# A change to a kernel

A Trainium2 kernel in Tile for eight cores. Each change is traced through the code before it is run; then its result is given, and at the end why.

## The inputs

From the reference program:

~~~python
D_MODEL = 2048
BATCH = 1
SEQ = 256
DEPTH = 2
N_MIXERS = 2
N_A_LAYERS = (DEPTH + 1) // 2
N_B_LAYERS = DEPTH // 2
DA_HEAD_DIM = 128
DA_HEADS = D_MODEL // (2 * DA_HEAD_DIM)
SW_HEAD_DIM = 64
SW_HEADS = D_MODEL // SW_HEAD_DIM
SW_KV_HEADS = SW_HEADS // 8
SW_GROUP = SW_HEADS // SW_KV_HEADS
SW_QKV_WIDTH = (SW_HEADS + 2 * SW_KV_HEADS) * SW_HEAD_DIM
WINDOW = 128
Q_BLOCK = 128
D_FF = 4 * D_MODEL
ROPE_THETA = 10000.0
LN_EPS = 1e-5
ALPHA = (2 * DEPTH) ** 0.25
BETA = (8 * DEPTH) ** -0.25
N_MOD = 6
kernel_name = "hybrid_diffattn_swa_sink_deepnorm_adaln"
_drawn_inputs = setup_float32
def setup_float32(seed: int = 0) -> dict:
    key = jax.random.key(0)
    ks = jax.random.split(key, 24)
    f32 = jnp.float32
    def nrm(k, shape, s):
        return jax.random.normal(k, shape, f32) * s
    D = D_MODEL
    return {
        "x": nrm(ks[0], (BATCH, SEQ, D), 1.0),
        "c": nrm(ks[1], (BATCH, D), 1.0),
        "w_ada": nrm(ks[2], (DEPTH, D, N_MOD * D), 0.2 * D ** -0.5),
        "b_ada": nrm(ks[3], (DEPTH, N_MOD * D), 0.02),
        "ln_mix_g": 1.0 + nrm(ks[4], (DEPTH, D), 0.02),
        "ln_mix_b": nrm(ks[5], (DEPTH, D), 0.02),
        "ln_mlp_g": 1.0 + nrm(ks[6], (DEPTH, D), 0.02),
        "ln_mlp_b": nrm(ks[7], (DEPTH, D), 0.02),
        "w_up": nrm(ks[8], (DEPTH, D, D_FF), D ** -0.5),
        "w_down": nrm(ks[9], (DEPTH, D_FF, D), BETA * D_FF ** -0.5),
        "a_w_qkv": nrm(ks[10], (N_A_LAYERS, D, 3 * D), D ** -0.5),
        "a_w_o": nrm(ks[11], (N_A_LAYERS, D, D), BETA * D ** -0.5),
        "a_lambda_q1": nrm(ks[12], (N_A_LAYERS, DA_HEAD_DIM), 0.1),
        "a_lambda_k1": nrm(ks[13], (N_A_LAYERS, DA_HEAD_DIM), 0.1),
        "a_lambda_q2": nrm(ks[14], (N_A_LAYERS, DA_HEAD_DIM), 0.1),
        "a_lambda_k2": nrm(ks[15], (N_A_LAYERS, DA_HEAD_DIM), 0.1),
        "a_subln_g": 1.0 + nrm(ks[16], (N_A_LAYERS, 2 * DA_HEAD_DIM), 0.02),
        "b_w_qkv": nrm(ks[17], (N_B_LAYERS, D, SW_QKV_WIDTH), D ** -0.5),
        "b_b_qkv": nrm(ks[18], (N_B_LAYERS, SW_QKV_WIDTH), 0.02),
        "b_sinks": nrm(ks[19], (N_B_LAYERS, SW_HEADS), 0.5),
        "b_w_o": nrm(ks[20], (N_B_LAYERS, D, D), BETA * D ** -0.5),
        "b_b_o": nrm(ks[21], (N_B_LAYERS, D), 0.02),
    }
def setup_float32(seed=0):
    import zlib
    import numpy as np
    out = dict(_drawn_inputs(seed))
    spreads = {}
    factors = {'a_lambda_q2': 3.091,
     'a_lambda_k2': 3.1,
     'a_subln_g': 22.42,
     'b_b_qkv': 7.227,
     'b_sinks': 8.0,
     'b_b_o': 3.819}
    for name, (base, spread) in spreads.items():
        noise = np.random.default_rng([zlib.crc32(name.encode()), seed]).standard_normal(out[name].shape)
        drawn = base * np.exp(spread * noise) if base else spread * noise
        out[name] = __import__('jax').numpy.asarray(drawn.astype(out[name].dtype))
    for name, factor in factors.items():
        out[name] = (out[name] * factor).astype(out[name].dtype)
    return out
def setup_inputs():
    return {k: jnp.asarray(v).astype(jnp.bfloat16) for k, v in setup_float32(0).items()}
~~~

## The kernel

This version passes the check below. Parts that the changes do not touch are left out, as marked.

~~~python
import math
import numpy as np
import ml_dtypes
from concourse import mybir, bass
F32 = mybir.dt.float32
BF = mybir.dt.bfloat16
ALU = mybir.AluOpType
ACT = mybir.ActivationFunctionType
AX = mybir.AxisListType.X
EPS = 1e-5
ALPHA = 4.0 ** 0.25
D = 2048
NEG = -1e30
GROUPS = [list(range(8))]
E8 = ("core_a", "core_b", "hbm")
def input_shard_spec():
    col3 = (None, None, E8)
    return {
        "w_up": col3,
        "w_down": (None, E8, None),
        "a_w_o": col3,
        "b_w_o": col3,
        "ln_mix_g": (None, E8),
        "ln_mix_b": (None, E8),
        "b_b_o": (None, E8),
        "b_sinks": (None, E8),
    }
def _tables():
    t = np.arange(256, dtype=np.float64)
    def rope(dim):
        inv = 1.0 / (10000.0 ** (np.arange(0, dim, 2, dtype=np.float64) / dim))
        ang = inv[:, None] * t[None, :]
        c, s = np.cos(ang), np.sin(ang)
        return np.concatenate([c, c], 0), np.concatenate([-s, s], 0)
    ca, sa = rope(128)
    cb, sb = rope(64)
    cb, sb = np.tile(cb, (2, 1)), np.tile(sb, (2, 1))
    i = np.arange(128)
    ident = np.eye(128)
    perm_a = np.zeros((128, 128))
    perm_a[(i + 64) % 128, i] = 1
    perm_b = np.zeros((128, 128))
    perm_b[(i // 64) * 64 + (i % 64 + 32) % 64, i] = 1
    dup = np.zeros((128, 128))
    dup[i % 64, i] = 1
    duprot = np.zeros((128, 128))
    duprot[(i % 64 + 32) % 64, i] = 1
    q, k = i[:, None], i[None, :]
    causal = np.where(k <= q, 0.0, NEG)
    prev = np.where(k > q, 0.0, NEG)
    grp = (i[:, None] // 8 == i[None, :] // 8) / D
    sel = np.zeros((128, 128))
    sel[:8] = i[None, :] % 8 == np.arange(8)[:, None]
    return np.concatenate(
        [ident, perm_a, prev, causal, ca, sa, perm_b, dup, duprot, cb / 8, sb / 8, grp, sel], 1
    ).astype(ml_dtypes.bfloat16)
def kernel(tc, ins, outs):
    nc = tc.nc
    x_in = ins["x"]
    out = outs[0]
    table = nc.inline_tensor(_tables())
    NA, NB = 1024, 1920
    NSEM = 40
    SYNC = mybir.DependencyInfo(mybir.DependencyClass.Sync, mybir.DependencyReason.DATA)
    sp = nc.sync.partition_id()
    ap_ = nc.scalar.partition_id()
    with (
        tc.sbuf_pool(name="w", bufs=13) as wp,
        tc.sbuf_pool(name="c", bufs=1) as cp,
        tc.sbuf_pool(name="t", bufs=2) as tp,
        tc.sbuf_pool(name="z", bufs=3) as zp,
        tc.sbuf_pool(name="res", bufs=3) as rp,
        tc.sbuf_pool(name="pay", bufs=1) as payp,
        tc.psum_pool(name="mm", bufs=4) as pm,
        tc.psum_pool(name="ax", bufs=2) as px,
        tc.psum_pool(name="sc", bufs=2) as psc,
        tc.manual_schedule(engines={mybir.EngineType.PE, mybir.EngineType.Pool, mybir.EngineType.DVE, mybir.EngineType.Activation, mybir.EngineType.SP}),
    ):
        crow = cp.tile([16, 128], BF, name="crow")
        nc.scalar.dma_start(out=crow[:], in_=ins["c"][0].rearrange("(k p) -> k p", p=128))
        cst = cp.tile([128, NB], BF, name="cst")
        csu = cp.tile([128, 256], BF, name="csu")
        nc.scalar.dma_start(out=cst[:, 0:128], in_=table[:, 0:128])
        rowa = cp.tile([12, 256], BF, name="rowa")
        nc.scalar.dma_start(out=rowa[:], in_=ins["b_ada"][:, :].rearrange("l (s n) -> (l s) n", s=6)[:, bass.ds(ap_ * 256, 256)])
        nc.scalar.preload_act_table(ACT.Silu)
        xo = cp.tile([128, 2, 256], BF, name="xo")
        nc.sync.dma_start(out=xo[:], in_=x_in[0][:, bass.ds(sp * 256, 256)].rearrange("(h p) d -> p h d", p=128))
        rowb = cp.tile([8, 256], BF, name="rowb")
        rowc = cp.tile([6, 256], BF, name="rowc")
        nc.vector.memset(rowc[:], 0.0)
        row8 = cp.tile([8, 2, 256], BF, name="row8")
        sink = cp.tile([128, 4], BF, name="sink")
        bq = ins["b_b_qkv"][0]
        def small_loads_b():
            for n, nm in enumerate(("a_lambda_q1", "a_lambda_k1", "a_lambda_q2", "a_lambda_k2")):
                nc.gpsimd.dma_start(out=rowb[n // 2:1 + n // 2, 128 * (n % 2):128 * (n % 2) + 128], in_=ins[nm][:, :])
            nc.gpsimd.dma_start(out=rowb[2:3, :], in_=ins["a_subln_g"][:, :])
            for n, nm in enumerate(("ln_mix_g", "ln_mix_b")):
                nc.gpsimd.dma_start(out=rowb[3 + 2 * n:5 + 2 * n, :], in_=ins[nm][:, :])
            nc.gpsimd.dma_start(out=rowb[7:8, :], in_=ins["b_b_o"][:, :])
        def small_loads_c():
            gp = nc.gpsimd.partition_id()
            for n, nm in enumerate(("ln_mlp_g", "ln_mlp_b")):
                nc.gpsimd.dma_start(out=rowc[2 * n:2 + 2 * n, :], in_=ins[nm][:, bass.ds(gp * 256, 256)])
                nc.gpsimd.dma_start(out=row8[:, n, :], in_=ins[nm][1].rearrange("(c n) -> c n", c=8))
            nc.gpsimd.dma_start(out=rowc[4:5, :], in_=bq[bass.ds(gp * 256, 256)].unsqueeze(0))
            nc.gpsimd.dma_start(out=rowc[5:6, 0:64], in_=bq[bass.ds((gp // 2) * 64 + 2048, 64)].unsqueeze(0))
            nc.gpsimd.dma_start(out=rowc[5:6, 64:128], in_=bq[bass.ds((gp // 2) * 64 + 2304, 64)].unsqueeze(0))
            nc.gpsimd.dma_start(out=sink[:], in_=ins["b_sinks"][0].partition_broadcast(128))
        queue = []
        WINDOW = 4
        units = {}
        def throttled(i):
            if len(queue) >= WINDOW:
                tc.add_manual_dep(i.ins, queue[-WINDOW].ins.name, SYNC, reason="throttle")
            queue.append(i)
        W = {}
        def load(srcs, shape, key):
            t = wp.tile([128, 4096], BF, name="wt", tag="w")
            v = t[:].rearrange("p (a b) -> p a b", b=shape)
            part = 1024 // shape
            for a0 in range(4):
                for n, (s, c0, c1) in enumerate(srcs):
                    sl = slice(a0 * part, a0 * part + part)
                    i = nc.sync.dma_start(out=v[:, sl, c0:c1], in_=s[:, sl, :])
                    throttled(i)
                    if n == 0:
                        units[key + (a0,)] = i
            W[key] = v
        def kview(w):
            return w.rearrange("(k p) n -> p k n", p=128)
        def load_ada(l, s):
            v = kview(ins["w_ada"][l])
            load([(v[:, :, bass.ds(sp * 256 + 2048 * s, 256)], 0, 256)], 256, ("ada", l, s))
        load_ada(0, 1)
        load_ada(0, 0)
        aq = kview(ins["a_w_qkv"][0])
        load([(aq[:, :, bass.ds(sp * 256, 256)], 0, 256)], 256, ("qkv0", 0))
        def load_mlp_up(l, tiles=range(4)):
            v = kview(ins["w_up"][l])
            for n in tiles:
                load([(v[:, :, 256 * n:256 * n + 256], 0, 256)], 256, ("up", l, n))
        def load_mlp_down(l):
            v = kview(ins["w_down"][l])
            for n in range(4):
                load([(v[:, :, 512 * n:512 * n + 512], 0, 512)], 512, ("dn", l, n))
        def load_rest():
            load([(aq[:, :, bass.ds(sp * 256 + 2048, 256)], 0, 256)], 256, ("qkv0", 1))
            throttled(nc.sync.dma_start(out=cst[:, 128:NA], in_=table[:, 128:NA]))
            load([(aq[:, :, bass.ds(sp * 256 + 4096, 256)], 0, 256)], 256, ("qkv0", 2))
            load([(kview(ins["a_w_o"][0]), 0, 256)], 256, ("wo", 0))
            load_ada(0, 2)
            load_ada(0, 4)
            load_ada(0, 3)
            load_mlp_up(0)
            load_mlp_down(0)
            throttled(nc.sync.dma_start(out=cst[:, NA:], in_=table[:, NA:NB]))
            load_ada(0, 5)
            load_ada(1, 1)
            load_ada(1, 0)
            bqv = kview(ins["b_w_qkv"][0])
            load([(bqv[:, :, bass.ds((sp // 2) * 64 + 2048, 64)], 0, 64),
                  (bqv[:, :, bass.ds((sp // 2) * 64 + 2304, 64)], 64, 128)], 256, ("kv1",))
            load([(bqv[:, :, bass.ds(sp * 256, 256)], 0, 256)], 256, ("q1",))
            load_ada(1, 2)
            load([(kview(ins["b_w_o"][0]), 0, 256)], 256, ("wo", 1))
            load_ada(1, 4)
            load_mlp_up(1, (0, 1))
            load_ada(1, 3)
            throttled(nc.sync.dma_start(out=csu[:], in_=table[:, NB:NB + 256]))
            load_mlp_up(1, (2, 3))
            load_ada(1, 5)
            load_mlp_down(1)
        ident = cst[:, 0:128]
        perm_a = cst[:, 128:256]
        wmask = cst[:, 256:512]
        causal = cst[:, 384:512]
        tCA, tSA = cst[:, 512:768], cst[:, 768:1024]
        perm_b = cst[:, 1024:1152]
        dup = cst[:, 1152:1280]
        duprot = cst[:, 1280:1408]
        tCB, tSB = cst[:, 1408:1664], cst[:, 1664:1920]
        warm = cp.tile([128, 4], F32, name="warm")
        nc.vector.memset(warm[:], 0.0)
        ones = cp.tile([128, 128], BF, name="ones")
        nc.vector.memset(ones[:], 1.0)
        onesd = cp.tile([128, 2], BF, name="onesd")
        nc.vector.memset(onesd[:], 1.0 / D)
        epst = cp.tile([128, 1], F32, name="epst")
        nc.vector.memset(epst[:], EPS)
        pc = px.tile([128, 1024], BF, name="pc", tag="ax")
        nc.tensor.transpose(pc[:, 0:16], crow[:], ident[0:16, 0:16])
        cact = cp.tile([128, 16], BF, name="cact")
        nc.scalar.activation(cact[:], pc[:, 0:16], ACT.Silu)
        nc.scalar.preload_act_table_set("natural_log_exp_and_others")
        xT = cp.tile([128, 2, 2, 128], BF, name="xT")
        p = pm.tile([128, 2, 2, 128], BF, name="ptx", tag="mm")
        for h in range(2):
            for j in range(2):
                nc.tensor.transpose(p[:, h, j, :], xo[:, h, j * 128:j * 128 + 128], ident)
        nc.vector.tensor_copy(xT[:], p[:])
        pt = px.tile([128, 1024], BF, name="pt", tag="ax")
        for j in range(2):
            nc.tensor.transpose(pt[:, 12 * j:12 * j + 12], rowa[:, 128 * j:128 * j + 128], ident[0:12, 0:12])
        cola = cp.tile([128, 2, 12], F32, name="cola")
        nc.vector.tensor_copy(cola[:].rearrange("p a b -> p (a b)"), pt[:, 0:24])
        def ada_b(l, s):
            return cola[:, :, 6 * l + s]
        mod = {}
        def ada(l, s):
            ada_mm(l, s)()
        def ada_mm(l, s, pool=None):
            w = W["ada", l, s]
            p = pool.tile([128, 512], F32, name="pada", tag="mm") if pool else px.tile([128, 512], F32, name="pada", tag="ax")
            for j in range(2):
                for k in range(16):
                    nc.tensor.matmul(p[:, j:j + 1], w[:, k, 128 * j:128 * j + 128], cact[:, k:k + 1], start=(k == 0), stop=(k == 15))
            def finish():
                m = cp.tile([128, 2], F32, name=f"mod{l}{s}")
                if s in (1, 2, 4, 5):
                    nc.vector.scalar_tensor_tensor(m[:], p[:, 0:2], 1.0, ada_b(l, s), ALU.add, ALU.add)
                else:
                    nc.vector.tensor_tensor(m[:], p[:, 0:2], ada_b(l, s), ALU.add)
                mod[l, s] = m
            return finish
        HOLDS = [
            (("qkv0", 1, 0), ("h", 0, 1)),
            (("up", 0, 0, 0), ("o", 0, 0)),
            (("up", 0, 1, 0), ("o", 0, 1)),
            (("up", 0, 1, 1), ("u", 0, 0)),
            (("up", 0, 2, 1), ("u", 0, 1)),
            (("ada", 1, 0, 2), ("r", 0, 0)),
            (("kv1", 3), ("v", 0, 0)),
            (("up", 1, 0, 0), ("o", 1, 0)),
            (("ada", 1, 3, 0), ("u", 1, 0)),
        ]
        def dest(shape, name, dt=BF):
            return cp.tile(shape, dt, name=name)
        shared = {}
        distinct = []
        for h in range(2):
            bo = dest([128, 8, 256], f"bo{h}")
            wd = 264 if h == 0 else 260
            bu = dest([128, 8, 264], f"bu{h}")
            br = dest([128, 8, 64], f"br{h}")
            shared["h", 0, h] = bu[:, :, 0:256]
            shared["res", 1, h] = br[:]
            for l in range(2):
                shared["o", l, h] = shared["r", l, h] = bo[:]
                shared["f", 1, h, l] = bu[64 * l:64 * l + 64, :, 0:256]
                shared["r", 2, h, l] = bo[:, :, 128 * l:128 * l + 128]
                shared["u", l, h] = shared["v", l, h] = bu[:, :, 0:wd]
                shared["su", l, h] = shared["sv", l, h] = bu[:, :, wd - 4:wd]
            shared["u", 1, h] = bu[:]
            shared["su", 1, h] = bu[:, :, 260:264]
            distinct += [bo, bu, br]
        xwarm = dest([128, 8, 4], "xwarm", F32)
        xgate = dest([128, 8, 2], "xgate", F32)
        shared["warm"], shared["gate"] = xwarm[:], xgate[:]
        distinct += [xwarm, xgate]
        with tc.collective(replica_groups=GROUPS, shared_outs=[t[:] for t in distinct], sems=NSEM) as cc:
            sems = list(cc.sems)
            def send(key, src, **kw):
                d = shared[key]
                s = sems.pop()
                cc.remote_dma_broadcast_einops(d, src, remote_sem=s, **kw)
                cc.wait_inc(s, 16, acquire=[d])
            AG = dict(repeat="R p f -> S p R f")
            A2A = dict(rearrange="R p S f -> S p R f")
            send("warm", warm[:], **AG)
            small_loads_b()
            ev = {}
            ada(0, 1)
            ada(0, 0)
            for h in range(2):
                pay = payp.tile([128, 264], BF, name="payh", tag=f"pay{h}")
                for j in range(2):
                    ev["h", 0, h] = nc.vector.tensor_scalar(pay[:, 128 * j:128 * j + 128], xT[:, h, j, :], mod[0, 1][:, j:j + 1], mod[0, 0][:, j:j + 1], ALU.mult, ALU.add)
                send(("h", 0, h), pay[:, 0:256], **AG)
            load_rest()
            small_loads_c()
            def columns(rows, n, name):
                pt = px.tile([128, 1024], BF, name="pt" + name, tag="ax")
                for j in range(2):
                    nc.tensor.transpose(pt[:, n * j:n * j + n], rows[:, 128 * j:128 * j + 128], ident[0:n, 0:n])
                c = cp.tile([128, 2, n], F32, name="col" + name)
                nc.vector.tensor_copy(c[:].rearrange("p a b -> p (a b)"), pt[:, 0:2 * n])
                return c
            colb = columns(rowb, 8, "b")
            mix_g, mix_b = [[colb[:, :, 3 + 2 * n + l] for l in range(2)] for n in range(2)]
            bo_col = colb[:, :, 7]
            lam_init = 0.8 - 0.6 * math.exp(-0.3 * 0)
            lpf = cp.tile([128, 2], F32, name="lpf")
            onesf = cp.tile([128, 128], F32, name="onesf")
            nc.vector.memset(onesf[:], 1.0)
            nc.vector.tensor_tensor(lpf[:], colb[:, 0, 0:2], colb[:, 1, 0:2], ALU.mult)
            pl = px.tile([128, 512], F32, name="pl", tag="ax")
            nc.tensor.matmul(pl[:, 0:2], onesf[:], lpf[:], start=True, stop=True)
            lex = cp.tile([128, 2], F32, name="lex")
            nc.scalar.activation(lex[:], pl[:, 0:2], ACT.Exp)
            nlam = cp.tile([128, 1], F32, name="nlam")
            nc.vector.tensor_scalar(nlam[:], lex[:, 1:2], lex[:, 0:1], lam_init, ALU.subtract, ALU.subtract)
            gsub = cp.tile([128, 2], F32, name="gsub")
            nc.vector.tensor_scalar(gsub[:], colb[:, :, 2], 1.0 - lam_init, None, ALU.mult)
            res = {}
            qk, vtok, q1, v1, z, st, hid, ab_up = {}, {}, {}, {}, {}, {}, {}, {}
            k0 = cp.tile([128, 2, 256], BF, name="k0")
            scale_a = 128 ** -0.5
            rot0 = {}
            def qkv0(h):
                d = shared["h", 0, h]
                for m in range(2):
                    qs = tp.tile([128, 2, 128], BF, name="qs", tag="qs", bufs=4)
                    p = pm.tile([128, 2, 128], F32, name="pqk", tag="mm")
                    for n in range(2):
                        for k in range(16):
                            nc.tensor.matmul(p[:, n, :], W["qkv0", m][:, k, 128 * n:128 * n + 128], d[:, k // 2, (k % 2) * 128:(k % 2) * 128 + 128], start=(k == 0), stop=(k == 15))
                    nc.scalar.activation(qs[:], p[:], ACT.Copy, scale=scale_a if m == 0 else 1.0)
                    rot0[h, m] = qs
                    yield
                pv = pm.tile([128, 512], F32, name="pv", tag="mm")
                for k in range(16):
                    nc.tensor.matmul(pv[:, 0:256], d[:, k // 2, (k % 2) * 128:(k % 2) * 128 + 128], W["qkv0", 2][:, k, :], start=(k == 0), stop=(k == 15))
                vt = cp.tile([128, 256], BF, name=f"vt{h}")
                nc.scalar.copy(vt[:], pv[:, 0:256])
                vtok[h] = vt
                yield
            def rope0(h, m):
                hs = slice(h * 128, h * 128 + 128)
                qs = rot0[h, m]
                pr = pm.tile([128, 2, 128], F32, name="prot", tag="mm")
                nc.tensor.matmul(pr[:], perm_a, qs[:], start=True, stop=True)
                t1 = tp.tile([128, 2, 128], BF, name="t1", tag=f"t1{m}")
                t2 = tp.tile([128, 2, 128], BF, name="t2", tag=f"t2{m}")
                nc.vector.tensor_tensor(t1[:], qs[:], tCA[:, hs].unsqueeze(1).to_broadcast([128, 2, 128]), ALU.mult)
                nc.vector.tensor_tensor(t2[:], pr[:], tSA[:, hs].unsqueeze(1).to_broadcast([128, 2, 128]), ALU.mult)
                if m == 0:
                    qk[h] = (t1, t2)
                else:
                    nc.vector.tensor_tensor(k0[:, :, hs], t1[:], t2[:], ALU.add)
            def attn0(h):
                nk = h + 1
                ks = slice(0, 128 * nk)
                s = psc.tile([128, 2, 256], F32, name="s", tag="s")
                for c in range(2):
                    for n in range(2):
                        nc.tensor.matmul(s[:, c, ks], qk[h][n][:, c, :], k0[:, c, ks], start=(n == 0), stop=False)
                    nc.tensor.matmul(s[:, c, h * 128:h * 128 + 128], ident, causal, start=False, stop=True)
                mx = tp.tile([128, 2], F32, name="mx")
                nc.vector.tensor_reduce(mx[:], s[:, 0:2, ks], AX, ALU.max, negate=True)
                e = tp.tile([128, 2, 256], BF, name="e", tag="e")
                sm = tp.tile([128, 2], F32, name="sm")
                for c in range(2):
                    nc.scalar.activation(e[:, c, ks], s[:, c, ks], ACT.Exp, bias=mx[:, c:c + 1], accum_out=sm[:, c:c + 1])
                yield
                rc = tp.tile([128, 3], F32, name="rc")
                nc.vector.reciprocal(rc[:, 0:2], sm[:])
                nc.vector.tensor_scalar(rc[:, 2:3], rc[:, 1:2], nlam[:], None, ALU.mult)
                a = tp.tile([128, 256], BF, name="a")
                nc.vector.tensor_scalar(a[:, ks], e[:, 0, ks], rc[:, 0:1], None, ALU.mult)
                nc.vector.scalar_tensor_tensor(a[:, ks], e[:, 1, ks], rc[:, 2:3], a[:, ks], ALU.mult, ALU.add)
                pt_ = px.tile([128, 1024], BF, name="pat", tag="ax")
                for b in range(nk):
                    nc.tensor.transpose(pt_[:, b * 128:b * 128 + 128], a[:, b * 128:b * 128 + 128], ident)
                aT = tp.tile([128, 256], BF, name="aT")
                nc.vector.tensor_copy(aT[:, ks], pt_[:, ks])
                yield
                po = pm.tile([128, 512], F32, name="po", tag="mm")
                for b in range(nk):
                    nc.tensor.matmul(po[:, 0:256], aT[:, b * 128:b * 128 + 128], vtok[b][:], start=(b == 0), stop=(b == nk - 1))
                sq = tp.tile([128, 256], BF, name="sq")
                rs = tp.tile([128, 1], F32, name="rs")
# ... lines 374 to 376 left out
                on = tp.tile([128, 256], BF, name="on")
                nc.scalar.activation(on[:], po[:, 0:256], ACT.Copy, scale=rs[:])
                yield
                pt_ = px.tile([128, 1024], BF, name="pot", tag="ax")
                o = tp.tile([128, 2, 128], BF, name="o")
                for j in range(2):
                    nc.tensor.transpose(pt_[:, j * 128:j * 128 + 128], on[:, j * 128:j * 128 + 128], ident)
                for j in range(2):
                    ev["o", 0, h] = nc.vector.tensor_scalar(o[:, j, :], pt_[:, j * 128:j * 128 + 128], gsub[:, j:j + 1], None, ALU.mult)
                send(("o", 0, h), o[:].rearrange("p a b -> p (a b)"), **AG)
                yield
            spare = []
            def heat0(n):
                p = px.tile([128, 512], F32, name="heat", tag="ax")
                for _ in range(n):
                    nc.tensor.matmul(p[:], ident, cst[:, 512:1024], start=True, stop=True)
            def heat(n):
                if not spare:
                    spare.append(psc.tile([128, 2, 256], F32, name="s", tag="s"))
                for _ in range(n):
                    nc.tensor.matmul(spare[0][:].rearrange("p a b -> p (a b)"), ident, cst[:, 512:1024], start=True, stop=True)
            k1 = cp.tile([128, 2, 256], BF, name="k1")
            nc.gpsimd.memset(k1[:], 0.0)
            ck = cp.tile([128, 256], BF, name="ck")
            sk = cp.tile([128, 256], BF, name="sk")
            ab_q = cp.tile([128, 3, 2], F32, name="abq")
            def tables1():
                for t, src in ((ck, tCB), (sk, tSB)):
                    nc.vector.tensor_scalar(t[:], src, 8.0, None, ALU.mult)
            def qkv1(h):
# ... lines 407 to 410 left out
                def project(n):
                    p = pm.tile([128, 130], F32, name="pq1", tag="mm")
                    w = W["q1",] if n < 2 else W["kv1",]
                    c0 = 128 * n if n < 2 else 0
                    for k in range(16):
                        nc.tensor.matmul(p[:, 0:wd], w[:, k, c0:c0 + 128], d[:, k // 2, k % 2, 0:wd], start=(k == 0), stop=(k == 15))
                    return p
                def centre(n, p):
                    if h == 0:
                        nc.vector.tensor_tensor(ab_q[:, n, :], p[:, 128:130], abq_bias[:, n, :], ALU.add)
                    t = tp.tile([128, 128], F32, name=f"tq{n}", tag=("tup", "rup", "tq")[n])
                    nc.vector.scalar_tensor_tensor(t[:], st["v", 0, h][:, 0:128], ab_q[:, n, 0:1], p[:, 0:128], ALU.mult, ALU.subtract)
                    return t
                def normalize(n, t):
                    nc.vector.tensor_tensor(t[:], t[:], st["v", 0, h][:, 128:256], ALU.mult)
                    qs = tp.tile([128, 128], BF, name=f"qs1{n}")
                    nc.scalar.activation(qs[:], t[:], ACT.Identity, bias=ab_q[:, n, 1:2], scale=-1.0)
                    return qs
                def rope_q(n, qs):
                    pr = px.tile([128, 128], F32, name="prq", tag="ax")
                    nc.tensor.matmul(pr[:], perm_b, qs[:], start=True, stop=True)
                    t1 = tp.tile([128, 128], BF, name="t11", tag=f"t1{n}")
                    t2 = tp.tile([128, 128], BF, name="t21", tag=f"t2{n}")
                    nc.vector.tensor_tensor(t1[:], qs[:], tCB[:, hs], ALU.mult)
                    nc.vector.tensor_tensor(t2[:], pr[:], tSB[:, hs], ALU.mult)
                    q1[h][n] = (t1, t2)
                def rope_k(kv):
                    pr = px.tile([128, 2, 128], F32, name="prk", tag="ax")
                    nc.tensor.matmul(pr[:, 0, :], dup, kv[:], start=True, stop=True)
                    nc.tensor.matmul(pr[:, 1, :], duprot, kv[:], start=True, stop=True)
                    t3 = tp.tile([128, 128], BF, name="t31")
                    t4 = tp.tile([128, 128], BF, name="t41")
                    nc.vector.tensor_tensor(t3[:], pr[:, 0, :], ck[:, hs], ALU.mult)
                    nc.vector.tensor_tensor(t4[:], pr[:, 1, :], sk[:, hs], ALU.mult)
                    return t3, t4
                def add_k(t3, t4):
                    for n in range(2):
                        rows = slice(64 * n, 64 * n + 64)
                        nc.vector.tensor_tensor(k1[rows, n, hs], t3[rows], t4[rows], ALU.add)
# ... lines 450 to 481 left out
                pvt = px.tile([128, 1024], BF, name="pvt", tag="ax")
                nc.tensor.transpose(pvt[:, 0:128], kv[:], ident)
                yield
                v1[h] = cp.tile([128, 64], BF, name=f"vd{h}")
                nc.scalar.copy(v1[h][:], pvt[:, 64:128])
                yield
            def attn1(h):
# ... lines 489 to 491 left out
                def scores(m):
                    s = spare.pop() if spare else psc.tile([128, 2, 256], F32, name="s", tag="s")
                    nm = tp.tile([128, 2], F32, name=f"nm{m}")
                    e = tp.tile([128, 2, 256], BF, name=f"e1{m}", tag=f"e{m}")
                    sm = tp.tile([128, 2], F32, name=f"sm{m}")
                    es = tp.tile([128, 2], F32, name=f"es{m}")
# ... lines 498 to 509 left out
                def scaled_probs(m):
                    e, sm, es = pairs[m]
                    nc.vector.tensor_tensor(sm[:], sm[:], es[:], ALU.add)
                    nc.vector.reciprocal(sm[:], sm[:])
                    nc.vector.tensor_scalar(e[:, 0, ks], e[:, 0, ks], sm[:, 0:1], None, ALU.mult)
                    if m == 0 or h == 1:
                        nc.vector.tensor_scalar(e[:, 1, ks], e[:, 1, ks], sm[:, 1:2], None, ALU.mult)
                    else:
                        nc.scalar.activation(e[:, 1, ks], e[:, 1, ks], ACT.Copy, scale=sm[:, 1:2])
                def transposed(m):
                    e, sm, es = pairs[m]
                    pt_ = px.tile([128, 2, 2, 128], BF, name="pat1", tag="ax")
                    for n in range(2):
                        for b in range(nk):
                            nc.tensor.transpose(pt_[:, b, n, :], e[:, n, b * 128:b * 128 + 128], ident)
                    pTs[m] = tp.tile([128, 2, 2, 128], BF, name=f"pT{m}")
                    nc.scalar.copy(pTs[m][:, 0:nk], pt_[:, 0:nk])
# ... lines 527 to 544 left out
                o = tp.tile([128, 2, 128], BF, name="o")
                for m in range(2):
                    if h:
                        po = psc.tile([128, 2, 256], F32, name="s", tag="s")[:, 0, 0:128]
                    else:
                        po = pm.tile([128, 128], F32, name="po1", tag="mm")[:]
# ... lines 551 to 553 left out
                    ev["o", 1, h] = nc.scalar.copy(o[:, m, :], po)
                send(("o", 1, h), o[:].rearrange("p a b -> p (a b)"), **AG)
                yield
            def small(shape, name):
                return cp.tile(shape, F32, name=name)
            aff = {}
            def affine(kind, l, g, b, gate, ml, s_sc, s_sh):
                ab = cp.tile([128, 2, 2], BF, name=f"ab{kind}{l}")
                nc.vector.tensor_tensor(ab[:, :, 0], g, mod[ml, s_sc][:], ALU.mult)
                af = small([128, 2], f"af{kind}{l}")
                nc.vector.tensor_copy(af[:], ab[:, :, 0])
                aff[kind, l] = (ab, af, gate)
                def shift():
                    t = small([128, 2], f"abt{kind}{l}")
                    nc.vector.tensor_tensor(t[:], b, mod[ml, s_sc][:], ALU.mult)
                    nc.vector.tensor_tensor(ab[:, :, 1], t[:], mod[ml, s_sh][:], ALU.add)
                if (ml, s_sh) in mod:
                    shift()
                return shift
            def push(kind, l, h, y):
                ab, af, gate = aff[kind, l]
                late = (kind, l) == ("u", 1)
                wd = 130 if h == 0 or late else 128
                whole = payp.tile([128, 264], BF, name="pay", tag=f"pay{h}")[:, 0:2 * wd + 4]
                pay = whole[:, 0:2 * wd].rearrange("p (a b) -> p a b", a=2)
                zt = zp.tile([128, 2, 128], BF, name="z")
                zz = tp.tile([128, 2, 128], BF, name="zz")
                for j in range(2):
                    nc.vector.scalar_tensor_tensor(zt[:, j, :], y[:, j, 0:128], gate[:, j:j + 1], res[kind, l, h][:, j, :], ALU.mult, ALU.add)
                nc.scalar.activation(zz[:], zt[:], ACT.Square)
                for j in range(2):
# ... lines 585 to 591 left out
                ps = px.tile([128, 512], F32, name="pst", tag="ax")
# ... lines 593 to 597 left out
                ev[kind, l, h] = nc.vector.tensor_tensor(whole[:, 2 * wd + 2:2 * wd + 4], ps[:, 0:2], hi, ALU.subtract)
                send((kind, l, h), whole, **AG)
                yield
            def rstd_of(mean, name):
                nv = tp.tile([128, 1], F32, name="nv" + name)
                nc.vector.tensor_scalar(nv[:], mean[:, 0:1], mean[:, 0:1], mean[:, 1:2], ALU.mult, ALU.subtract)
                rs = tp.tile([128, 1], F32, name="rs" + name)
                nc.scalar.activation(rs[:], nv[:], ACT.Ln, bias=epst[:], scale=-1.0)
                nc.scalar.activation(rs[:], rs[:], ACT.Exp, scale=-0.5)
                return rs
            def stats(kind, l, h):
                d = shared["s" + kind, l, h]
                ss = tp.tile([128, 2], F32, name="ss")
                nc.vector.tensor_reduce(ss[:], d.rearrange("p r (a f) -> p f r a", a=2), mybir.AxisListType.XY, ALU.add)
                rs = rstd_of(ss, "t")
                dg = tp.tile([128, 3, 128], BF, name="dg")
                nc.vector.tensor_scalar(dg[:, 0, :], ident, ss[:, 0:1], None, ALU.mult)
                yield
                nc.vector.tensor_scalar(dg[:, 1, :], ident, rs[:], None, ALU.mult)
                nc.vector.scalar_tensor_tensor(dg[:, 2, :], ident, rs[:], dg[:, 1, :], ALU.mult, ALU.subtract)
                yield
                ps = px.tile([128, 512], F32, name="pst2", tag="ax")
                nc.tensor.matmul(ps[:, 0:256], ones[:], dg[:, 0:2, :], start=True, stop=False)
                nc.tensor.matmul(ps[:, 128:256], ones[:], dg[:, 2, :], start=False, stop=True)
                t = zp.tile([128, 256], F32, name="st")
                nc.scalar.copy(t[:], ps[:, 0:256])
                st[kind, l, h] = t
                yield
            def residual(kind, l, h, nkey, ga, ba):
                s_ = st[kind, l, h]
                t = tp.tile([128, 2, 128], F32, name="rt", tag="rt")
                r = rp.tile([128, 2, 128], F32, name="res", tag="res")
                nc.vector.tensor_tensor(t[:], z[kind, l, h][:], s_[:, 0:128].unsqueeze(1).to_broadcast([128, 2, 128]), ALU.subtract)
                nc.vector.tensor_tensor(t[:], t[:], s_[:, 128:256].unsqueeze(1).to_broadcast([128, 2, 128]), ALU.mult)
                for j in range(2):
                    nc.scalar.activation(r[:, j, :], t[:, j, :], ACT.Identity, bias=ba[:, j:j + 1], scale=ga[:, j:j + 1])
                res[nkey + (h,)] = r
            def scaled(tag, src, m, add=None):
                r = small([128, 2], f"scl{tag}")
                if add is None:
                    nc.vector.tensor_scalar(r[:], src, m, None, ALU.mult)
                else:
                    nc.vector.scalar_tensor_tensor(r[:], src, m, add, ALU.mult, ALU.add)
                return r
            def wo(l, h):
                d = shared["o", l, h].rearrange("p r (j t) -> p r j t", j=2)
                p = pm.tile([128, 2, 256], F32, name="pwo", tag="mm")
                for j in range(2):
                    for k in range(16):
                        nc.tensor.matmul(p[:, j, 0:128], W["wo", l][:, k, j * 128:j * 128 + 128], d[:, k // 2, k % 2, :], start=(k == 0), stop=(k == 15))
                    yield
                yield from push("u", l, h, p)
            held = {}
            def up(l, h, lag=1):
                late = l == 1
                wd = 130 if h == 0 or late else 128
                used = 129 if late else wd
                d = shared["u", l, h][:, :, 0:2 * wd].rearrange("p r (j t) -> p r j t", j=2)
                if h == 0:
                    hid[l] = cp.tile([128, 8, 256], BF, name="hid")
                    ab_up[l] = small([128, 8, 2], f"abup{l}")
                s_, done = None, 0
                def close(n, t):
                    r = tp.tile([128, 128], F32, name="rup", tag="rup4", bufs=3)
                    nc.scalar.activation(r[:], t[:], ACT.Relu, bias=ab_up[l][:, n, 1:2], scale=-1.0)
                    nc.scalar.activation(hid[l][:, n, h * 128:h * 128 + 128], r[:], ACT.Square)
                def close_first(n):
                    t = held.pop(n)
                    nc.vector.tensor_tensor(hid[l][:, n, 0:128], t[:], t[:], ALU.mult)
                def finish(n, t):
                    nc.vector.tensor_tensor(t[:], t[:], s_[:, 128:256], ALU.mult)
                    if late and h == 0:
                        held[n] = t
                        return
                    close(n, t)
                ps, ts = {}, {}
                def evac(n):
                    if late:
                        nc.vector.tensor_copy(ab_up[l][:, n, h:h + 1], ps[n][:, 128:129])
                        if h:
                            nc.scalar.activation(held[n][:], held[n][:], ACT.Relu, bias=ab_up[l][:, n, 1:2], scale=-1.0)
                    elif h == 0:
                        nc.vector.tensor_copy(ab_up[l][:, n, :], ps[n][:, 128:130])
                    if n:
                        finish(n - 1, ts[n - 1])
                    if late and h == 0:
                        ts[n] = tp.tile([128, 128], F32, name="tuph", tag="tuph", bufs=8)
                    else:
                        ts[n] = tp.tile([128, 128], F32, name="tup", tag="tup4", bufs=3)
                    nc.vector.scalar_tensor_tensor(ts[n][:], s_[:, 0:128], ab_up[l][:, n, 0:1], ps[n][:, 0:128], ALU.mult, ALU.subtract)
                    if late and h and n:
                        close_first(n - 1)
                    if n == 7:
                        finish(7, ts[7])
                        if late and h:
                            close_first(7)
                for n in range(8):
                    w = W["up", l, n // 2]
                    c0 = (n % 2) * 128
                    ps[n] = p = pm.tile([128, 512], F32, name="pup", tag="mm")
                    for k in range(16):
                        nc.tensor.matmul(p[:, 0:used], w[:, k, c0:c0 + 128], d[:, k // 2, k % 2, 0:used], start=(k == 0), stop=(k == 15))
                    if n >= lag:
                        s_ = st["u", l, h]
                        todo = n + 1 if n == 7 else n
                        for m in range(done, todo):
                            evac(m)
                        done = todo
                    yield
            def down0(h):
                src = cp.tile([128, 8, 256], BF, name=f"dsrc{h}")
                for g in range(4):
                    w = W["dn", 0, g]
                    for f in range(4):
                        if f % 2 == 0:
                            p = pm.tile([128, 2, 128], F32, name="pdn", tag="mm")
                        for k in range(8):
                            nc.tensor.matmul(p[:, f % 2, :], w[:, k, f * 128:f * 128 + 128], hid[0][:, k, h * 128:h * 128 + 128], start=(k == 0), stop=(k == 7))
                        if f % 2:
# ... lines 717 to 722 left out
                            if (g, f) == (3, 3):
                                send(("r", 0, h), src[:], **A2A)
                            yield
            def fold0(h):
                d = shared["r", 0, h]
                p = pm.tile([128, 2, 128], F32, name="pfold", tag="mm")
                for r in range(8):
                    nc.tensor.matmul(p[:].rearrange("p a b -> p (a b)"), ident, d[:, r, :], start=(r == 0), stop=(r == 7))
                yield
                yield from push("v", 0, h, p)
            def resend(h):
                r = res["t", 1, h]
                src = cp.tile([128, 8, 2, 2, 16], BF, name=f"rsrc{h}")
                for j in range(2):
                    v = r[:, j, :].rearrange("p (s t) -> p s t", s=8)
                    nc.vector.tensor_copy(src[:, :, 0, j, :], v)
                    nc.vector.tensor_tensor(src[:, :, 1, j, :], v, src[:, :, 0, j, :], ALU.subtract)
                send(("res", 1, h), src[:].rearrange("p s a j t -> p s (a j t)"), **A2A)
            turn = [0]
            def down1(h):
                whole = cp.tile([128, 2, 8, 16, 8], BF, name=f"dsrc{h}")
                order = [(c, half) for c in range(8) for half in range(2)]
                if h:
                    steps = ((0, 0), (0, 1), (2, 0), (4, 0), (6, 0), (2, 1), (4, 1), (6, 1))
                    order = [(c + i, half) for c, half in steps for i in range(2)]
                ps = {}
                def evac(q):
                    c, half = order[q]
                    dst = whole[:, half, :, :, c]
                    s_ = ps[q].rearrange("p (s t) -> p s t", s=8)
                    gt = xgate[:, c, half:half + 1]
                    if q % 2:
                        ev["last"] = nc.vector.tensor_scalar(dst, s_, gt, None, ALU.mult)
                    else:
                        nc.scalar.activation(dst, s_, ACT.Copy, scale=gt)
                    if c == 7:
                        send(("r", 2, h, half), whole[:, half].rearrange("p s t c -> p s (t c)"), **A2A)
                for q in range(16):
                    c, half = order[q]
                    n = 2 * c + half
                    w = W["dn", 1, n // 4]
                    f = n % 4
                    if turn[0] // 2 % 2:
                        p = px.tile([128, 512], F32, name="pdl", tag="ax")[:, 0:128]
                    else:
                        p = pm.tile([128, 512], F32, name="pdl", tag="mm")[:, 0:128]
                    turn[0] += 1
                    ps[q] = p
                    for k in range(8):
                        nc.tensor.matmul(p, w[:, k, f * 128:f * 128 + 128], hid[1][:, k, h * 128:h * 128 + 128], start=(k == 0), stop=(k == 7))
                    if q % 2 == 0:
                        continue
                    evac(q - 1)
                    evac(q)
                    yield
            grow = cp.tile([128, 2, 256], F32, name="grow")
            def rows1():
                pr = pm.tile([128, 512], F32, name="prow", tag="mm")
                nc.tensor.matmul(pr[:], sel8, row8[:].rearrange("p a b -> p (a b)"), start=True, stop=True)
                nc.vector.tensor_copy(grow[:].rearrange("p a b -> p (a b)"), pr[:])
                nc.vector.tensor_copy(grpf[:], csu[:, 0:128])
            sel8 = csu[0:8, 128:256]
            grpf = small([128, 128], "grpf")
            def tail(h):
                dr = shared["res", 1, h].rearrange("p c (a j t) -> p a j t c", a=2, j=2)
                rst = tp.tile([128, 2, 2, 128], BF, name="rst")
                nc.vector.tensor_copy(rst[:].rearrange("p a j (t c) -> p (a j) t c", c=8), dr.rearrange("p a j t c -> p (a j) t c"))
                yield
                ps, sums = [], []
                for j in range(2):
                    d = shared["r", 2, h, j]
                    if h:
                        p = pm.tile([128, 128], F32, name="pfl", tag="mm")[:]
                    else:
                        p = psc.tile([128, 2, 256], F32, name="s", tag="s")[:, 0, 0:128]
                    for a in range(2):
                        nc.tensor.matmul(p, rst[:, a, j, :], ident, start=(a == 0), stop=False)
                    for r in range(8):
                        nc.tensor.matmul(p, d[:, r, :], ident, start=False, stop=(r == 7))
                    sp_ = tp.tile([128, 2], F32, name=f"sfp{j}")
                    junk = tp.tile([128, 128], BF, name="junk")
                    nc.scalar.activation(junk[:], p, ACT.Square, accum_out=sp_[:, 1:2])
                    nc.vector.tensor_reduce(sp_[:, 0:1], p, AX, ALU.add)
                    ps.append(p)
                    sums.append(sp_)
                    yield
                pg = px.tile([128, 512], F32, name="pg", tag="ax")
                for j in range(2):
                    nc.tensor.matmul(pg[:, 0:2], grpf[:], sums[j][:], start=(j == 0), stop=(j == 1))
                t = [tp.tile([128, 128], F32, name=f"tf{j}") for j in range(2)]
                def scale(j):
                    nc.vector.scalar_tensor_tensor(t[j][:], ps[j], pg[:, 0:1], grow[:, 0, 128 * j:128 * j + 128], ALU.subtract, ALU.mult)
                rs = rstd_of(pg, "f")
                scale(0)
                scale(1)
                fo = tp.tile([128, 256], BF, name="fo")
                for j in range(2):
                    nc.vector.scalar_tensor_tensor(fo[:, 128 * j:128 * j + 128], t[j][:], rs[:], grow[:, 1, 128 * j:128 * j + 128], ALU.mult, ALU.add)
                for g in range(2):
                    send(("f", 1, h, g), fo[64 * g:64 * g + 64], **AG)
                dst = out[0][h * 128:h * 128 + 128, :].flatten().rearrange("(r p n) -> p r n", r=8, n=256)
                for g in range(2):
                    i = nc.sync.dma_start(out=dst[64 * g:64 * g + 64], in_=shared["f", 1, h, g])
                    if h == 0:
                        tc.add_manual_dep(i.ins, ev["last"].ins.name, SYNC, reason="hold")
                yield
            def go(g, n=99):
                for _ in range(n):
                    if next(g, g) is g:
                        break
            qa, qb, aa, ab_ = qkv0(0), qkv0(1), attn0(0), attn0(1)
            go(qa, 1)
            go(qb, 1)
            go(qa, 1)
            rope0(0, 0)
            rope0(0, 1)
            go(qb, 1)
            go(qa)
            go(aa, 1)
            rope0(1, 0)
            go(qb)
            go(aa, 1)
            rope0(1, 1)
            heat0(1)
            go(aa, 1)
            heat0(2)
            go(ab_, 1)
            go(aa)
            mod02 = ada_mm(0, 2, pm)
            mod04 = ada_mm(0, 4, pm)
            heat0(3)
            go(ab_, 1)
            mod02()
            mod04()
            for h in range(2):
                res["u", 0, h] = rp.tile([128, 2, 128], F32, name="res", tag="res")
                nc.vector.tensor_scalar(res["u", 0, h][:], xT[:, h], ALPHA, None, ALU.mult)
            heat0(2)
            go(ab_, 1)
            heat0(2)
            wa, wb = wo(0, 0), wo(0, 1)
            shift0 = affine("u", 0, mix_g[0], mix_b[0], mod[0, 2], 0, 4, 3)
            go(wa, 1)
            go(ab_)
            go(wa, 1)
            mod03 = ada_mm(0, 3, pm)
            go(wa, 1)
            mod03()
            shift0()
            go(wa)
            colc = columns(rowc, 6, "c")
            mlp_g, mlp_b = [[colc[:, :, 2 * n + l] for l in range(2)] for n in range(2)]
            abq_bias = cp.tile([128, 3, 2], F32, name="abqb")
            nc.vector.memset(abq_bias[:], 0.0)
            nc.vector.tensor_copy(abq_bias[:, 0:2, 1], colc[:, :, 4])
            nc.vector.tensor_copy(abq_bias[:, 2:3, 1], colc[:, 0:1, 5])
            nsink = cp.tile([128, 4], F32, name="nsink")
            nc.vector.tensor_scalar(nsink[:], sink[:], -1.0, None, ALU.mult)
            sinkf = cp.tile([128, 4], F32, name="sinkf")
            nc.vector.tensor_copy(sinkf[:], sink[:])
            ga0 = scaled("a", mix_g[0], ALPHA)
            ba0 = scaled("b", mix_b[0], ALPHA)
            heat0(4)
            go(wb)
            ua, ub = up(0, 0), up(0, 1)
            sa, sb = stats("u", 0, 0), stats("u", 0, 1)
            go(ua, 1)
            go(sa)
            go(ua, 5)
            go(sb, 2)
            go(ua)
            go(ub, 1)
            go(sb)
            go(ub, 2)
            residual("u", 0, 0, ("v", 0), ga0, ba0)
            go(ub, 3)
            da, db = down0(0), down0(1)
            go(da, 4)
            go(ub)
            tables1()
            go(da)
            ada(0, 5)
            go(db, 2)
            ada(1, 1)
            shift0 = affine("v", 0, mlp_g[0], mlp_b[0], mod[0, 5], 1, 1, 0)
            fa, fb = fold0(0), fold0(1)
            go(fa, 2)
            ada(1, 0)
            shift0()
            go(fa)
            go(db, 1)
            residual("u", 0, 1, ("v", 0), ga0, ba0)
            go(db, 2)
            qa, qb = qkv1(0), qkv1(1)
            aa, ab_ = attn1(0), attn1(1)
            sa, sb = stats("v", 0, 0), stats("v", 0, 1)
            go(sa, 2)
            go(qa, 1)
            go(db, 1)
            go(sa)
            go(qa, 1)
            go(db)
            go(qa, 1)
            go(qa, 2)
            mod12 = ada_mm(1, 2, pm)
            go(qa, 1)
            go(qa, 1)
            go(aa, 1)
            go(fb, 1)
            go(qa, 1)
            go(fb, 1)
            go(aa, 1)
            mod12()
            heat(2)
            go(fb)
            heat(6)
            go(qa)
            go(aa, 1)
            heat(1)
            go(aa, 1)
            go(aa)
            wa, wb = wo(1, 0), wo(1, 1)
            heat(2)
            go(qb, 1)
            go(sb, 1)
            go(sb, 1)
            ga1 = scaled("a1", mlp_g[0], ALPHA)
            gb = small([128, 2], "gbo")
            nc.vector.tensor_tensor(gb[:], mod[1, 2][:], bo_col, ALU.mult)
            ba1 = scaled("b1", mlp_b[0], ALPHA, gb[:])
            go(qb, 1)
            go(sb)
            residual("v", 0, 0, ("u", 1), ga1, ba1)
            mod14 = ada_mm(1, 4, pm)
            go(qb, 1)
            mod14()
            shift1 = affine("u", 1, mix_g[1], mix_b[1], mod[1, 2], 1, 4, 3)
            go(wa, 3)
            go(qb, 2)
            go(wa)
            go(qb, 1)
            heat(7)
            go(qb, 1)
            go(ab_, 1)
            go(ab_, 1)
            go(qb)
            ua, ub = up(1, 0, 2), up(1, 1)
            sa, sb = stats("u", 1, 0), stats("u", 1, 1)
            go(ua, 1)
            go(ab_, 1)
            go(sa, 1)
            go(ua, 1)
            go(ab_, 1)
            go(sa, 1)
            go(ab_)
            rows1()
            go(sa)
            residual("v", 0, 1, ("u", 1), ga1, ba1)
            ga2 = scaled("a2", mix_g[1], ALPHA)
            ba2 = scaled("b2", mix_b[1], ALPHA)
            go(ua, 1)
            mod13 = ada_mm(1, 3)
            mod13()
            shift1()
            go(ua, 1)
            go(wb, 3)
            go(ua, 1)
            go(wb)
            go(ua, 3)
            go(sb, 2)
            go(ua)
            go(ub, 1)
            go(sb)
            go(ub, 1)
            residual("u", 1, 0, ("t", 1), ga2, ba2)
            go(ub, 1)
            resend(0)
            go(ub, 1)
            go(ub)
            ada(1, 5)
            send("gate", mod[1, 5][:], **AG)
            da, db = down1(0), down1(1)
            ta, tb = tail(0), tail(1)
            go(da, 2)
            residual("u", 1, 1, ("t", 1), ga2, ba2)
            go(db, 1)
            go(da, 1)
            resend(1)
            go(da, 1)
            go(db, 1)
            go(da, 2)
            go(ta, 1)
            go(db, 1)
            go(da)
            go(tb, 1)
            go(db, 2)
            go(ta, 1)
            go(db, 1)
            go(ta, 1)
            go(db)
            go(tb, 1)
            go(ta)
            spare[:] = [pm.tile([128, 2, 256], F32, name="heat", tag="mm")]
            heat(3)
            go(tb)
            for unit, event in HOLDS:
                tc.add_manual_dep(units[unit].ins, ev[event].ins.name, SYNC, reason="hold")
~~~

## The check

Each version is built for the chip and then run in the instruction-level simulator with its race detector on. The run must end, and the outputs must be finite and agree with the reference within bounds. A version can fail by a data race, a semaphore race, a deadlock, NaN or inf, wrong values, a read of memory that it has not written, or a refusal by the build. The simulator fills memory that was never written with NaN and refuses most reads of bytes that still belong to an earlier tile. Tile gives a tile its slot at its first write; tiles of one tag take their slots in the order in which the code first writes them, while other ready work may be reordered; a deadlock over slots is found when the kernel is built.

## Change 1, to the kernel above

~~~diff
--- before.py
+++ after.py
@@ -167,9 +167,10 @@
             load([(kview(ins["b_w_o"][0]), 0, 256)], 256, ("wo", 1))
             load_ada(1, 4)
             load_mlp_up(1, (0, 1))
+            throttled(nc.sync.dma_start(out=csu[:], in_=table[:, NB:NB + 256]))
+            load_mlp_up(1, (2,))
             load_ada(1, 3)
-            throttled(nc.sync.dma_start(out=csu[:], in_=table[:, NB:NB + 256]))
-            load_mlp_up(1, (2, 3))
+            load_mlp_up(1, (3,))
             load_ada(1, 5)
             load_mlp_down(1)
         ident = cst[:, 0:128]
@@ -233,7 +234,7 @@
             (("ada", 1, 0, 2), ("r", 0, 0)),
             (("kv1", 3), ("v", 0, 0)),
             (("up", 1, 0, 0), ("o", 1, 0)),
-            (("ada", 1, 3, 0), ("u", 1, 0)),
+            (("up", 1, 2, 0), ("u", 1, 0)),
         ]
         def dest(shape, name, dt=BF):
             return cp.tile(shape, dt, name=name)
@@ -966,31 +967,32 @@
             go(ab_, 1)
             go(ab_, 1)
             go(qb)
-            ua, ub = up(1, 0, 2), up(1, 1)
+            ua, ub = up(1, 0, 4), up(1, 1)
             sa, sb = stats("u", 1, 0), stats("u", 1, 1)
-            go(ua, 1)
+            go(ua, 2)
             go(ab_, 1)
             go(sa, 1)
             go(ua, 1)
             go(ab_, 1)
+            go(ua, 1)
+            go(ab_)
             go(sa, 1)
-            go(ab_)
             rows1()
             go(sa)
             residual("v", 0, 1, ("u", 1), ga1, ba1)
             ga2 = scaled("a2", mix_g[1], ALPHA)
             ba2 = scaled("b2", mix_b[1], ALPHA)
-            go(ua, 1)
+            go(ua, 2)
             mod13 = ada_mm(1, 3)
             mod13()
             shift1()
-            go(ua, 1)
             go(wb, 3)
-            go(ua, 1)
+            heat(1)
             go(wb)
-            go(ua, 3)
+            go(ua)
             go(sb, 2)
-            go(ua)
+            ada(1, 5)
+            send("gate", mod[1, 5][:], **AG)
             go(ub, 1)
             go(sb)
             go(ub, 1)
@@ -999,8 +1001,6 @@
             resend(0)
             go(ub, 1)
             go(ub)
-            ada(1, 5)
-            send("gate", mod[1, 5][:], **AG)
             da, db = down1(0), down1(1)
             ta, tb = tail(0), tail(1)
             go(da, 2)
~~~

### Trace

1. The hunks, in order.
 - Loads: `csu` now goes out after `load_mlp_up(1, (0, 1))`, then ("up",1,2), ("ada",1,3), ("up",1,3). This touches pool `w` (13 slots), the SP queue and the throttle queue.
 - `HOLDS`: the wait on event ("u",1,0) moves from unit ("ada",1,3,0) to ("up",1,2,0).
 - Schedule: `up(1, 0, 4)` replaces `up(1, 0, 2)`, and the `go(ua, ...)` calls are regrouped around `ab_`, `sa` and `rows1()`. This touches PSUM tag "mm" (4 slots).
 - `heat(1)` is added between `go(wb, 3)` and `go(wb)` (tag "s", 2 slots).
 - `ada(1, 5)` and `send("gate", ...)` move ahead of `up(1, 1)`. This touches tag "ax", one semaphore and `xgate`.

2. Does the new load order starve pool `w`? Counting `load` calls, the first is ("ada",0,1); ("up",0,0..3) are 10 to 13, ("dn",0,0..3) are 14 to 17, ("ada",0,5) is 18, ("ada",1,1) is 19, and ("up",1,0) and ("up",1,1) are 26 and 27. Then ("up",1,2) is 28, ("ada",1,3) is 29, ("up",1,3) is 30, ("ada",1,5) is 31, and ("dn",1,0..3) are 32 to 35. Load 28 needs 15 tiles freed, the 15th being ("dn",0,0), last read in `down0`. Load 35 needs 22 freed, the 22nd being ("kv1",), last read by `qkv1(1)`. All those readers stand before `ua` starts, so no load waits on a consumer behind its own weight.

3. Can the moved hold make a cycle? Unit ("up",1,2,0) waits for `ev["u", 1, 0]`, set in `push` by `go(wa)`. That push needs ("wo",1) and ("ada",1,2), loads 24 and 23, plus ("ada",1,4), load 25, for `affine("u", 1, ...)`. All precede 28 on SP. `csu` now lies ahead of the hold, and `rows1()`, its first reader, comes later in the code. The hold closes on the load order.

4. Does lag 4 index correctly inside `up`? At n = 0..3 the test `n >= lag` is false. At n = 4, `todo = 4` and evac runs 0..3. At n = 5 evac(4), at n = 6 evac(5), and at n = 7 `todo = 8` runs evac(6) and evac(7). Each index is visited once. The held tiles use `tag="tuph", bufs=8`, eight tiles for eight slots. The indices are sound, but four PSUM tiles stay open until n = 4.

5. How many "mm" slots are held, and who asks next? `tc.psum_pool(name="mm", bufs=4)` gives tag "mm" four slots. Each trip of `up` does `ps[n] = p = pm.tile([128, 512], F32, name="pup", tag="mm")` and yields once.
 - `go(ua, 2)`: n = 0, 1; ps[0] and ps[1] are written.
 - `go(ab_, 1)`, `go(sa, 1)`, then `go(ua, 1)`: ps[2].
 - `go(ab_, 1)`, then `go(ua, 1)`: ps[3].
 None has been evacuated; the reads of all four come only in the n = 4 trip. So tag "mm" is full with four live tiles. The attention steps between them use "s" for `po` when h = 1; attn1 is partly left out, but it cannot free a `pup` tile.

6. The next writer of "mm" in the code is `rows1()`: `pr = pm.tile([128, 512], F32, name="prow", tag="mm")`, then `nc.tensor.matmul(pr[:], sel8, ...)`. Prow is the fifth tile and needs one of ps[0..3] released. The earliest release is ps[0], after evac(0)'s `tensor_copy` and `scalar_tensor_tensor`.

7. What does evac(0) need? It reads `s_[:, 0:128]`, where `s_ = st["u", 1, 0]`. `stats` has three yields: `dg[:, 0]`, then `dg[:, 1]` and `dg[:, 2]`, then the matmuls into `pst2` with `nc.scalar.copy(t[:], ps[:, 0:256])`. Before `rows1()` there are exactly two `go(sa, 1)`. The third stage, which writes `st`, is `go(sa)` after `rows1()`.

8. Does any engine order force the cycle? `tc.manual_schedule` names PE, Pool, DVE, Activation and SP, so their instruction order is that of the code.
 - On PE, the prow matmul stands ahead of the `pst2` matmuls. Prow waits for ps[0]'s release, the release waits for evac(0), evac(0) waits for `st`, and `st` waits for `pst2`, behind prow on PE.
 - On DVE, `nc.vector.tensor_copy(grow..., pr[:])` waits for prow and stands ahead of evac(0), so evac(0) is blocked there as well.
 The Trainium skill's PSUM and TensorE pages say matmuls start in program order and only LDWEIGHTS is pulled ahead, and that VectorE's queue is strict FIFO; no hardware reordering breaks either link.

9. Is there another way out, such as prow taking a slot from an older "mm" tile? Four live `pup` tiles occupy all four slots, so whatever older tiles release has already been consumed by them. In the version before, `up(1, 0, 2)` had only n = 0 and 1 written before `rows1()`: two live tiles, and prow took a third slot. The difference is the two extra trips.

10. Would ps[4] at n = 4 alone also deadlock? Its matmul waits for ps[0]'s release; evac(0) is on DVE and nothing in it reads ps[4]. With `st` already written, that wait ends. The fault belongs to prow, not to lag 4 by itself.

11. The remaining places.
 - `heat(1)`: `spare` was emptied by `spare.pop()` in `scores`, so a new "s" tile is taken and written only by PE from `ident` and `cst`. Its release needs no reader, and `tail(0)` takes "s" later.
 - `ada(1, 5)` reads load 31; its slot was ("dn",0,1)'s, read long before.
 - `mod[1, 5]` is written by `finish()` before `send("gate", ...)` reads it. The number of `sems.pop()` calls is unchanged and their order is the same on every core. `xgate` is read only in `down1`, which is still later.
 - After n = 5 only ps[5] is open, so `pwo` in `wo(1, 1)` has a slot.

12. Weighing: loads, hold, gate and heat close. The slot cycle prow → ps[0] → evac(0) → `st` → `pst2` → prow depends only on code order and four slots, so it is met on every schedule that keeps the named engines in code order. The only doubt is whether the scheduler may lift `pst2` and evac(0) over `rows1()`; `manual_schedule` on both engines speaks against that. The forecast is a deadlock over "mm" slots, found when the kernel is built.

Verdict before the run: it deadlocks (chance of passing: 5 in 100).

### Result

The version deadlocked.

~~~text
concourse.bass_interp.DeadlockException: Deadlock detected!
Tile prow_2496 (needed by I-2497, InstMatmult from kernel.py::782) is waiting for a slot of tag 'mm' of pool 'mm' (bufs=4); all of that tag's slots are held by pup_2380, pup_2397, pup_2434, pup_2462.
If the tiles on a line above must be live at the same time, raise bufs= for their tag or give some of them another tag.
Core 0, ins I-2498, InstTensorCopy from kernel.py::783 deadlocked waiting for instruction I-2497, InstMatmult from kernel.py::782 to complete in instruction I-2498
Core 0, ins I-2499, InstTensorCopy from kernel.py::784 deadlocked waiting for instruction I-2498, InstTensorCopy from kernel.py::783 to start in instruction I-2499
Core 0, ins I-2501, InstMatmult from kernel.py::621 deadlocked waiting for instruction I-2497, InstMatmult from kernel.py::782 to start in instruction I-2501
Core 0, ins I-2502, InstMatmult from kernel.py::622 deadlocked waiting for instruction I-2501, InstMatmult from kernel.py::621 to start in instruction I-2502
Core 0, ins I-2504, InstTensorCopy from kernel.py::624 deadlocked waiting for instruction I-2502, InstMatmult from kernel.py::622 to complete in instruction I-2504
Core 0, ins I-2504, InstTensorCopy from kernel.py::624 deadlocked waiting for instruction I-2501, InstMatmult from kernel.py::621 to complete in instruction I-2504
Core 0, ins I-2507, InstTensorTensor from kernel.py::631 deadlocked waiting for instruction I-2499, InstTensorCopy from kernel.py::784 to start in instruction I-2507
Core 0, ins I-2508, InstTensorTensor from kernel.py::632 deadlocked waiting for instruction I-2507, InstTensorTensor from kernel.py::631 to complete in instruction I-2508
Core 0, ins I-2509, InstActivation from kernel.py::634 deadlocked waiting for instruction I-2508, InstTensorTensor from kernel.py::632 to complete in instruction I-2509
Core 0, ins I-2509, InstActivation from kernel.py::634 deadlocked waitin
~~~

## Trying a fix

Steps 5 to 8 found it: prow_2496 waits for an "mm" slot; pup_2380, pup_2397, pup_2434 and pup_2462 hold all four. The repair must put both prow's matmul and the grow copy after evac(0). Swapping `rows1()` with `go(sa)` alone leaves DVE blocked.

~~~diff
--- before.py
+++ after.py
@@ -978,5 +978,4 @@
             go(ab_)
             go(sa, 1)
-            rows1()
             go(sa)
             residual("v", 0, 1, ("u", 1), ga1, ba1)
@@ -984,4 +983,5 @@
             ba2 = scaled("b2", mix_b[1], ALPHA)
             go(ua, 2)
+            rows1()
             mod13 = ada_mm(1, 3)
             mod13()
~~~

After `go(ua, 2)`, evac(0) to evac(4) stand ahead of prow on DVE and only ps[5] is open, so prow finds a slot. `csu`, grow and grpf keep their order against the hold and `tail`. The remaining risk is lag 4: ps[4] now waits for a release by evac(0), which stands later in the code but on DVE with `st` available. A fault in the moved gate or hold could still appear; neither shows a cycle. Chance of passing: 85 in 100.

The patched version passed the check.

The pass confirms that `prow` finds a slot after `go(ua, 2)` with lag 4 kept, and the patch cures the fault for the check; the patched version was not run on a chip. It adds no dependency and gives up only the early place of `rows1()`. "The repair must put both" is false: by the code, `rows1()` before the fourth trip of `ua` would also take a free slot. The swap called blocked was not run.

## Why change 1 failed

The rule is from the code and the message: a tile that needs a slot waits for a release, and where `manual_schedule` keeps the engines in code order, the release never comes when it depends on work behind the waiter on its own engine, or behind an instruction on another engine that itself waits for the waiter, as evac(0) stands behind the grow copy on DVE. Before the change, `up(1, 0, 2)` had two trips written at `rows1()`, which left slots free without any evacuation. It was that count, not the order of `rows1()` and the last `go(sa)`, that protected these lines.

On a chip. The build stops while the instructions are being ordered, so no program exists and nothing reaches a chip.

The trace in hindsight. The forecast was right, and steps 5 to 8 decided it. The doubt in step 12, whether `pst2` might be lifted over `rows1()`, is settled by I-2501 waiting for I-2497 to start. Step 5 leaned on the partly left-out `attn1`, and step 11 on left-out lines of it for the emptied `spare`. Step 10 is borne out: the patched version keeps lag 4, writes `st` before the n = 4 trip and passes. The moved loads, hold, gate and `heat(1)` that steps 2, 3 and 11 closed stand unchanged in it, though no run tested one of them alone.

To carry over. When a change raises the lag between filling and evacuating PSUM tiles, count the live tiles of the tag at each later first write in code order. Where they fill the slots, check that neither the first evacuation nor what it reads stands behind that write on the same engine, or behind a reader of the new tile on another engine.
